# Adaptive-norm transformer layers with three attention types and gated feed-forward blocks

A Trainium2 kernel in raw Bass, and a series of changes to it. Each change is traced through the code, then its result is given.

Each pass of `Fori(0, L)` runs a gated feed-forward block, a mixing block with three kinds of attention, and a second feed-forward block, each scaled and shifted by adaptive-norm columns. Every engine has its own instruction queue, and explicit semaphores with `wait_ge` and `then_inc` order them. The sync queue fills the `raw` weight slots; the scalar queue copies them into `whi` and the vector queue keeps the remainder in `wlo`, while activations are split the same way into `hhi` and `hlo`, so that `three` forms one product from three matmuls. The eight PSUM banks in `PS` are shared under several names, for example `DB` for block outputs, `PROJ` for projections and `TPB` for transposes. A bank passes from its reader back to the tensor queue through counts such as `xn_ready`, `pair_read`, `o_read` and `proj_act`.

## The inputs

The reference program's inputs, by name, type and shape:

~~~text
x: float32 [1, 256, 1024]
c: float32 [1, 1024]
w_ada: float32 [2, 1024, 9216]
b_ada: float32 [2, 9216]
norm_ffn1: float32 [2, 1024]
w_gate1: float32 [2, 1024, 2816]
w_up1: float32 [2, 1024, 2816]
w_down1: float32 [2, 2816, 1024]
norm_mix: float32 [2, 1024]
w_in: float32 [2, 1024, 3656]
qn_a: float32 [2, 64]
kn_a: float32 [2, 64]
qn_c: float32 [2, 64]
kn_c: float32 [2, 64]
g_out: float32 [2, 1024]
w_out: float32 [2, 1024, 1024]
norm_ffn2: float32 [2, 1024]
w_gate2: float32 [2, 1024, 2816]
w_up2: float32 [2, 1024, 2816]
w_down2: float32 [2, 2816, 1024]
~~~

## The kernel

This version passes the check below. Parts that the changes do not touch are left out, as marked.

~~~python
from contextlib import ExitStack
import numpy as np
import concourse.bass as bass
from concourse import mybir
F32 = mybir.dt.float32
F32R = mybir.dt.float32r
BF16 = mybir.dt.bfloat16
I32 = mybir.dt.int32
ALU = mybir.AluOpType
ACT = mybir.ActivationFunctionType
AX_X = mybir.AxisListType.X
P = 128
HD = 64
H_A, H_B, H_C, H_I = 4, 4, 8, 8
DILATIONS = ((128, 1), (512, 4), (2048, 16))
EPS = 1e-6
NEG = -1e30
TAKEN = -3e38
CW = 256
NSLOT = 3
N_MOD = 9
GRP = 4
def slopes():
    n = H_A + H_C
    every = np.exp2(np.float32(-8.0) * np.arange(1, n + 1, dtype=np.float32) / np.float32(n))
    return [float(s) for i, s in enumerate(every) if i % 3 == 2], [float(s) for i, s in enumerate(every) if i % 3 != 2]
def build(nc, x, c, w_ada, b_ada, norm_ffn1, w_gate1, w_up1, w_down1, norm_mix, w_in, qn_a, kn_a, qn_c, kn_c,
          g_out, w_out, norm_ffn2, w_gate2, w_up2, w_down2, out):
    _, S, D = x.shape
    L = w_in.shape[0]
    FF = w_gate1.shape[2]
    KT = D // P
    TT = S // P
    NF = FF // CW
    FT = FF // P
    HALF = 512
    TOPK = min(256, S // 4)
# ... lines 38 to 40 left out
    CHUNKS = [("qi", 0), ("qi", 1), ("ki", 0), ("kc", 0), ("qc", 0), ("vc", 0), ("kb", 0), ("qb", 0),
              ("kc", 1), ("qc", 1), ("ka", 0), ("qa", 0), ("vb", 0), ("vc", 1), ("va", 0)]
    NC = len(CHUNKS)
    NORMED = [n for n, (k, _) in enumerate(CHUNKS) if k in ("ka", "qa", "kc", "qc")]
    GAIN = {"qa": 0, "ka": 1, "qc": 2, "kc": 3}
    OUT_CHUNKS = [(0, 1), (1, 1), (2, 1), (3, 1), (4, 2), (6, 2)]
    U_FFN = (0, NF + NC // NSLOT + len(OUT_CHUNKS) // NSLOT)
    U_IN = NF
    U_OUT = NF + NC // NSLOT
    U_LAYER = U_FFN[1] + NF
    ADA_L = N_MOD * D // CW
    AHEAD = 2 * D // CW
    MID = ADA_L - 3 * NF
    CT = CW // P
    assert MID == 3 and KT * N_MOD == ADA_L * CT
    ADA_PRE = 2
    ADA_TURNS = (NF + 2 + NF, NF + 1)
    wide = lambda w: w.rearrange("l (k p) n -> p (l k) n", p=P)
    v_gate, v_up, v_down = map(wide, (w_gate1, w_up1, w_down1))
    v_gate2, v_up2, v_down2 = map(wide, (w_gate2, w_up2, w_down2))
    v_in, v_out, v_ada = map(wide, (w_in, w_out, w_ada))
    x_v = x.rearrange("b (t p) d -> p (b t) d", p=P)
    out_v = out.rearrange("b (t p) d -> p (b t) d", p=P)
    ctx = ExitStack()
    with ctx:
        def sb(name, shape, dt=F32):
            return ctx.enter_context(nc.sbuf_tensor(name, shape, dt))
        def sem(name):
            return ctx.enter_context(nc.semaphore(name))
        raws = sb("raw", [P, NSLOT, 8 * CW])
        raw = [raws[:, k, :] for k in range(NSLOT)]
        whi = [sb(f"whi{k}", [P, 8 * CW], F32R) for k in range(NSLOT)]
        wlo = [sb(f"wlo{k}", [P, 8 * CW], F32R) for k in range(NSLOT)]
        ada = sb("ada", [P, 2, KT, CW])
        xs = sb("xs", [P, TT, D])
        xn = sb("xn", [P, TT, D])
        hTf = sb("hTf", [P, KT, S])
        hhi = sb("hhi", [P, KT, S], F32R)
        hlo = sb("hlo", [P, KT, S], F32R)
        gate = sb("gate", [P, D])
        room = sb("room", [P, 24, S])
        sqr = sb("sqr", [P, 2, S])
        rqk = sb("rqk", [P, 2, S])
        selb = sb("selb", [P, P + S])
        kiT = sb("kiT", [P, S])
        wi = sb("wi", [P, TT, H_I])
        aliA = sb("aliA", [P, H_A, S])
        aliC = sb("aliC", [P, H_C, S])
        causal = sb("causal", [P, S])
        strictT = sb("strictT", [P, S], BF16)
        ident = sb("ident", [P, P])
        ones = sb("ones", [P, P])
        heads1 = sb("heads1", [P, P])
        upper = sb("upper", [P, P])
        zero16 = sb("zero16", [P, P], BF16)
        LG = [sb(f"LG{k}", [P, 4 * S]) for k in range(2)]
        pT = sb("pT", [P, 3, GRP, P])
        eb = sb("eb", [P, GRP * (S + P)])
        guhi = sb("guhi", [P, 2 * S], F32R)
        gulo = sb("gulo", [P, 2 * S], F32R)
        top8 = sb("top8", [P, 8])
        cT = sb("cT", [P, KT])
        acc = sb("acc", [P, 2, CW])
        modc = sb("modc", [P, (N_MOD + 2) * KT])
        biasL = sb("biasL", [P, N_MOD, KT])
        cols = sb("cols", [P, L, KT, 13])
# ... lines 107 to 123 left out
        GATE_HELD = (0, 3 * D, 0)
        GATE_BIAS = (0, 1, 0)
        pre_ada = [ada[:, :, :, :]] + [raws[:, 0:2, :].rearrange("p a (k n) -> p a k n", k=KT), heads[:, :, :].rearrange("p (a k) n -> p a k n", a=2)] + [ada[:, :, :, :]]
        pre_acc = [acc[:, 0:2, :]] + [w.rearrange("p (a n) -> p a n", a=2) for w in (gate[:, 0:HALF], gate[:, HALF:D], eb[:, 0:HALF])]
        rows = vs[0:N_MOD + 4, :, :]
        score = acc
# ... lines 130 to 146 left out
        PS = [ctx.enter_context(nc.psum_tensor(f"bank{i}", [P, HALF], F32)) for i in range(8)]
        DB = PS[0:4]
        GB, UB0, UB1, SB_ = PS[4], PS[5], PS[6], PS[7]
        PROJ = [PS[0], PS[1], PS[7]]
        EVEN, ODD, SSB, TRB, PVB = PS[3], PS[4], PS[2], PS[5], PS[6]
        CUM = (PS[2], PS[0], PS[1])
# ... lines 153 to 211 left out
        PAIRS = ["rel0", "rel1", "rel2", "C00", "C01", "Z0", "Z1", "C10", "C11", "A0", "A1"]
        SOFT = ["C00", "C01", "C10", "C11", "A0", "A1"]
        TRS = [(s, b) for s in SOFT for b in range(int(s[-1]) + 1)]
        PVS = ["C00", "C01", "C10", "B0", "C11", "B1", "A0", "A1"]
        PAIR_READS = PAIRS[3:]
        TPB = ((PS[4], PS[5]), (PS[6], PS[7]))
        GATES = ((PS[4], PS[5]), (PS[2], PS[3]), (PS[4], PS[5]))
        LATE = ("A1",)
        LOGITS = [LG[0], LG[1], zf[:, GRP * (S + P):KT * S], LG[0], LG[1], eb]
        TR_BANK = [PS[7] if tr in (("C11", 1), ("A1", 0)) else TRB for tr in TRS]
        PV_BANK = [PS[2] if job in ("B0", "B1", "A1") else PVB for job in PVS]
        def last_in_bank(banks, n):
            return max([m + 1 for m in range(n) if banks[m] is banks[n]], default=0)
        def in_pair(job):
            return (PS[0], PS[1]) if job in LATE else (EVEN, ODD)
        def width(job):
            return P * (int(job[-1]) + 1)
        def logits_of(job):
            return LOGITS[SOFT.index(job)][:, 0:GRP * width(job)].rearrange("p (h s) -> p h s", h=GRP)
        def chunk_cols(w, n=CW):
            return w[:, :].rearrange("p (k n) -> p k n", k=8)[:, :, 0:n]
        def at_cols(start, n):
            return slice(start, start + n) if isinstance(start, int) else bass.ds(start, n)
        def turn(l, n):
            return l * U_LAYER + n
        def copied(n):
            return sum(m not in NORMED for m in range(n + 1))
        def nth(l, per_layer, n):
            return l * per_layer + n
        def ada_turn(l, slot, n):
            return ADA_PRE + l * ADA_TURNS[slot] + n
        MODC_PRE = 1
        MODC_L = 4
        ACC_L = NF + MID + NF
        NB = 3
        GROUPS = [H_A * HD, H_B * HD, H_C * HD]
        NN = 4 * TT
        NORM_AT = {0: 0, 1: 1, 3: 2, 2: 3}
        @block.sync
        def _(sp):
            sp.dma_start(cT[:, :], c.rearrange("b (k p) -> p (b k)", p=P), allow_slow_non_contiguous=True).then_inc(c_in, 16)
            sp.dma_start(rows[0:N_MOD, :, :], b_ada.rearrange("l (m d) -> m l d", d=D)).then_inc(rows_in, 16)
            for n, g in enumerate((norm_ffn1, norm_mix, norm_ffn2, g_out)):
                sp.dma_start(rows[N_MOD + n:N_MOD + n + 1, :, :], g.rearrange("(a l) d -> a l d", a=1)).then_inc(rows_in, 16)
            for n, g in enumerate((qn_a, kn_a, qn_c, kn_c)):
                for half in range(2):
                    sp.dma_start(qkg[half * HD:half * HD + HD, :, n], g.rearrange("l p -> p l"),
                                 allow_slow_non_contiguous=True).then_inc(gains_in, 16)
            sp.wait_ge(ada_full[0], 16)
            sp.dma_start(xs[:, :, :], x_v).then_inc(x_in, 16)
            def fill(slot, use, dst, src, waited=False):
                if not waited:
                    sp.wait_ge(split_done[slot], use + 1)
                sp.dma_start(dst, src).then_inc(raw_full[slot], 16)
            def gate_up(use, k0, f0, wg, wu):
                fill(0, use, chunk_cols(raw[0]), wg[:, at_cols(k0, KT), at_cols(f0, CW)])
                fill(1, use, chunk_cols(raw[1]), wu[:, at_cols(k0, KT), at_cols(f0, CW)])
            def down(use, r0, wd):
                fill(2, use, raw[2][:, :].rearrange("p (k n) -> p k n", k=2), wd[:, bass.ds(r0, 2), :])
            def gate_bias(l, n):
                sp.dma_start(LG[GATE_BIAS[n]][:, :], b_ada[bass.ds(l, 1), (3 * n + 2) * D:(3 * n + 3) * D]
                             .rearrange("a d -> (a d)").partition_broadcast(P)).then_inc(bias_full[GATE_BIAS[n]], 16)
            def ffn(l, base, wg, wu, wd, *gates):
                with sp.Fori(0, NF - 1) as i:
                    use, k0, f0, r0 = (sp.snap(v) for v in (turn(l, base) + i, l * KT, i * CW + CW, l * FT + i * 2))
                    down(use, r0, wd)
                    gate_up(sp.snap(use + 1), k0, f0, wg, wu)
                for n in gates:
                    gate_bias(l, n)
                down(turn(l, base) + (NF - 1), sp.snap(l * FT + (NF - 1) * 2), wd)
            sp.wait_ge(acc_ready, 2)
            gate_up(0, 0, 0, v_gate, v_up)
            QA = CHUNKS.index(("qa", 0))
# ... lines 285 to 307 left out
            def fill(slot, turn_, row, col):
                pool.wait_ge(ada_used[slot], turn_)
                pool.dma_start(ada[:, slot, :, :], v_ada[:, row, col]).then_inc(ada_full[slot], 16)
# ... lines 311 to 334 left out
        def _(act):
            act.wait_ge(c_in, 16)
            act.activation(cT[:, :], cT[:, :], ACT.Silu).then_inc(silu_c, 1)
            def split_hi(slot, use, pieces=None):
                act.wait_ge(raw_full[slot], (use + 1) * 16)
                if pieces is None:
                    pieces = [(whi[slot][:, :], raw[slot][:, :])]
                for dst, src in pieces:
                    last = act.activation(dst, src, ACT.Copy)
                last.then_inc(hi_full[slot], 1)
            def root(t, counts):
                act.drain()
                for a, b in ((0, 1),) if len(counts) == 1 else ((0, 2), (2, 3)):
                    act.activation(rs[:, t, a:b], ss[:, t, a:b], ACT.Ln, scale=1.0 / counts[a], bias=eps[:, :])
                act.drain()
                act.activation(rs[:, t, 0:len(counts)], rs[:, t, 0:len(counts)], ACT.Exp, scale=-0.5).then_inc(rs_ready, 1)
# ... lines 351 to 358 left out
            def high_of_h(l, n):
                if n < 3:
                    act.wait_ge(mods_ready, nth(l, NB, n + 1))
                for t in range(TT):
# ... lines 363 to 370 left out
                    act.wait_ge(hTf_ready, nth(l, NN, NORM_AT[n] * TT + t + 1))
                    act.activation(hhi[:, :, t * P:(t + 1) * P], hTf[:, :, t * P:(t + 1) * P], ACT.Copy).then_inc(hhi_ready, 1)
            def ffn_step(l, which, i, ahead, after):
                base = turn(l, U_FFN[which])
                n = nth(l, 2 * NF, which * NF) + i
                act.wait_ge(g_done, n + 1)
                act.activation(silu, GB[:, :], ACT.Silu).then_inc(silu_ready, 1)
                split_hi(2, base + i)
                for ft in range(2):
                    act.wait_ge(gu_ready, n * 2 + ft + 1)
                    act.activation(guhi[:, ft * S:(ft + 1) * S], guf[:, ft * S:(ft + 1) * S], ACT.Copy).then_inc(guhi_ready, 1)
                    if ft == 0 or ahead:
                        split_hi(ft, after + i if ahead else after)
                if not ahead:
                    split_hi(1, after)
            def ffn(l, which, after):
                with act.Fori(0, NF - 1) as i:
                    ffn_step(l, which, i, True, turn(l, U_FFN[which] + 1))
                ffn_step(l, which, NF - 1, False, turn(l, after))
                act.preload_act_table_set("natural_log_exp_and_others")
            def mix_split(l, n):
# ... lines 392 to 399 left out
            def evacuate(l, n):
                kind, part = CHUNKS[n]
                bank = PROJ[n % 3]
                act.wait_ge(proj_done, nth(l, NC, n + 1))
                if n in NORMED:
                    act.activation(sqr[:, :, :], bank[:, :].rearrange("p (a s) -> p a s", a=2), ACT.Square).then_inc(sq_ready, 1)
                    return
                both = bank[:, :].rearrange("p (a s) -> p a s", a=2)
                if kind == "qi":
                    last = act.activation(qk1[:, 2 * part:2 * part + 2, :], both, ACT.Copy)
                elif kind == "ki":
                    act.activation(kiT[:, :], bank[:, 0:S], ACT.Copy)
                    last = act.activation(wi[:, :, :], bank[:, S:S + TT * H_I].rearrange("p (t h) -> p t h", t=TT), ACT.Copy)
                elif kind in ("qb", "kb"):
# ... lines 414 to 440 left out
            def copy_pT(l, job, *blocks):
                for b in blocks:
                    n = TRS.index((job, b))
                    act.wait_ge(tr_done, nth(l, len(TRS), n + 1))
                    act.activation(pT[:, n % 3, :, :], TR_BANK[n][:, :].rearrange("p (h t) -> p h t", h=GRP), ACT.Copy).then_inc(pT_ready, 1)
# ... lines 446 to 453 left out
            def stick_exps(l):
                for j in range(3):
                    act.wait_ge(zc_ready, nth(l, 3, j + 1))
                    part = z1 if j == 2 else z0[:, 2 * j:2 * j + 2, :]
                    act.activation(part, part, ACT.Exp).then_inc(a_ready, 1)
# ... lines 459 to 519 left out
        def _(dve):
# ... lines 521 to 578 left out
            def weigh_ada(turns, slots, sums):
                for slot, n in zip(slots, turns):
                    dve.wait_ge(ada_full[slot], n * 16)
                weigh_rows(sums, ada[:, slots[0]:slots[-1] + 1, :, :])
                for slot in slots:
                    dve.drain().then_inc(ada_used[slot], 1)
            def weigh_mid(l, m):
                sums = acc[:, m:m + 1, :] if m < 2 else held[:, 0:CW].rearrange("p (a n) -> p a n", a=1)
                weigh_ada([ada_turn(l, m % 2, NF + m // 2 + 1)], [m % 2], sums)
            def read_modc(done, dst, bank):
                dve.wait_ge(modc_done, done)
                return dve.tensor_copy(dst, bank)
            def open_gate(l, n):
                dve.wait_ge(bias_full[GATE_BIAS[n]], 16 * (l + 1 if n == 1 else nth(l, 2, n // 2 + 1)))
                dve.wait_ge(gate_done, nth(l, NB, n + 1))
                for half in range(2):
                    cut = slice(half * HALF, (half + 1) * HALF)
                    last = dve.tensor_tensor(gate[:, cut], GATES[n][half][:, :], LG[GATE_BIAS[n]][:, cut], ALU.add)
                last.then_inc(gate_read, 1)
# ... lines 598 to 604 left out
            def refine(l, n, t, groups, counts):
# ... lines 606 to 614 left out
                src = xs if n < 3 else xn
                for cut, g in (((0, HALF), 0), ((HALF, D), 0)) if n < 3 else (((0, 256), 0), ((256, 512), 1), ((512, D), 2)):
                    last = dve.tensor_scalar(xn[:, t, cut[0]:cut[1]], src[:, t, cut[0]:cut[1]], rs[:, t, g:g + 1], tn[:, t, g:g + 1], ALU.mult, ALU.mult)
                    if cut[1] in (HALF, D):
                        last.then_inc(xn_ready, 1)
            def transposed(l, n, gain, shift):
                for t in range(TT):
                    dve.wait_ge(tp_done, nth(l, 4 * 2 * TT, (NORM_AT[n] * TT + t) * 2 + 2))
                    bank = TPB[t][1]
                    for k in range(4):
                        last = dve.tensor_scalar(hTf[:, 4 + k, t * P:(t + 1) * P], bank[:, k * P:(k + 1) * P], gain[:, 4 + k:5 + k],
                                                 None if shift is None else shift[:, 4 + k:5 + k], ALU.mult,
                                                 **({} if shift is None else {"op1": ALU.add}))
                    last.then_inc(hTf_ready, 1)
                for t in range(TT):
                    dve.wait_ge(hhi_ready, nth(l, NN, NORM_AT[n] * TT + t + 1))
                    tok = slice(t * P, (t + 1) * P)
                    dve.tensor_tensor(hlo[:, :, tok], hTf[:, :, tok], hhi[:, :, tok].bitcast(F32), ALU.subtract).then_inc(h_ready, 1)
            def modulation(l, n, sums):
                dve.drain()
# ... lines 635 to 639 left out
            def boundary(l, n):
                for t in range(TT):
                    refine(l, n, t, 1, [D])
                    if n == 1 and t == 0:
                        modulation(l, 1, PS[6][:, 0:2 * KT])
                transposed(l, n, modA, modB)
            def residual(l, n):
# ... lines 647 to 649 left out
                for t in range(TT):
                    dve.wait_ge(d_done, nth(l, NB * TT, n * TT + t + 1))
                    for half in range(2):
                        cut = slice(half * HALF, (half + 1) * HALF)
                        dve.tensor_tensor(xn[:, t, cut], DB[2 * t + half][:, :], gate[:, cut], ALU.mult)
                    dve.drain()
                    if n == 1:
                        dve.tensor_tensor(xs[:, t, :], xs[:, t, :], xn[:, t, :], ALU.add).then_inc(x_ready, 1)
                    else:
                        dve.scalar_tensor_tensor(xs[:, t, :], xn[:, t, :], 0.5, xs[:, t, :], ALU.mult, ALU.add).then_inc(x_ready, 1)
            def ffn_step(l, which, i, ahead, after):
                base = turn(l, U_FFN[which])
                n = nth(l, 2 * NF, which * NF) + i
                if which == 0:
                    weigh_ada([ada_turn(l, k, i + 1) for k in range(2)], [0, 1],
                              held[:, at_cols(i * (2 * CW), 2 * CW)].rearrange("p (a n) -> p a n", a=2))
                else:
                    weigh_ada([ada_turn(l, 0, NF + 2 + i + 1)], [0], held[:, at_cols(i * CW + CW, CW)].rearrange("p (a n) -> p a n", a=1))
                dve.wait_ge(hi_full[2], base + i + 1)
                dve.tensor_tensor(wlo[2][:, 0:D], raw[2][:, 0:D], whi[2][:, 0:D].bitcast(F32), ALU.subtract)
                dve.wait_ge(silu_ready, n + 1)
                for ft in range(2):
                    cut = slice(ft * S, (ft + 1) * S)
                    dve.wait_ge(u_done, n * 2 + ft + 1)
                    dve.tensor_tensor(guf[:, cut], silu[:, cut], (UB0, UB1)[ft][:, 0:S], ALU.mult).then_inc(gu_ready, 1)
                    dve.wait_ge(guhi_ready, n * 2 + ft + 1)
                    dve.tensor_tensor(gulo[:, cut], guf[:, cut], guhi[:, cut].bitcast(F32), ALU.subtract).then_inc(gulo_ready, 1)
                    if ft == 0:
                        dve.tensor_tensor(wlo[2][:, D:2 * D], raw[2][:, D:2 * D], whi[2][:, D:2 * D].bitcast(F32), ALU.subtract).then_inc(split_done[2], 1)
                split_lo(0, after + i if ahead else after)
                if ahead:
                    split_lo(1, after + i)
            def ffn(l, which, after):
                with dve.Fori(0, NF - 1) as i:
                    ffn_step(l, which, i, True, turn(l, U_FFN[which] + 1))
                ffn_step(l, which, NF - 1, False, turn(l, after))
                residual(l, 2 * which)
            def mix_split(l, n):
                slot = n % NSLOT
# ... lines 689 to 703 left out
            def weigh(l, j):
# ... lines 705 to 709 left out
                for h in range(n_heads):
                    head = h + (4 if j == 2 else 0)
                    src = LG[j % 2][:, (h % 2) * HALF + (h // 2) * w:(h % 2) * HALF + (h // 2 + 1) * w]
                    if head == 0:
                        last = dve.tensor_scalar(sc, src, wi[:, t, 0:1], None, ALU.mult)
# ... lines 715 to 729 left out
            def select(t):
                w = P * (t + 1)
                dve.tensor_scalar(selb[:, t * P:t * P + w], score[:, t, 0:w], TAKEN, NEG, ALU.not_equal, ALU.mult)
                dve.drain()
            def logits(l, job):
# ... lines 735 to 740 left out
                if j >= 3:
                    dve.wait_ge(tr_done, nth(l, len(TRS), TRS.index((SOFT[j - 3], int(SOFT[j - 3][-1]))) + 1))
                for odd_, bank in enumerate((even, odd)):
                    last = dve.scalar_tensor_tensor(lg[:, odd_::2, :], bank[:, 0:2 * w].rearrange("p (h s) -> p h s", h=2), HD ** -0.5,
                                                    bias[:, odd_::2, S - w:S], ALU.mult, ALU.add)
                last.then_inc(pair_read, 1)
                dve.drain()
                if job[0] == "A":
                    t = int(job[-1])
                    dve.tensor_tensor(lg, lg, selb[:, t * P:t * P + w].unsqueeze(1).to_broadcast([P, GRP, w]), ALU.add)
                    dve.drain()
                dve.tensor_reduce(mx[:, j, :], lg, AX_X, ALU.max)
                dve.drain()
                dve.tensor_scalar(mx[:, j, :], mx[:, j, :], -1.0, None, ALU.mult).then_inc(logits_ready, 1)
            def read_out(l, job):
# ... lines 756 to 767 left out
                else:
                    dve.tensor_tensor(dst.rearrange("p (h d) -> p h d", h=GRP), src.rearrange("p (h d) -> p h d", h=GRP),
                                      rsm[:, j, :].unsqueeze(2).to_broadcast([P, GRP, HD]), ALU.mult).then_inc(o_read, 1)
            def stick_logits(l, st):
                z = (z0, z1)[st]
                w = S - st * P
                dve.wait_ge(pair_done, nth(l, len(PAIRS), PAIRS.index(f"Z{st}") + 1))
                for odd_, bank in enumerate((EVEN, ODD)):
                    last = dve.scalar_tensor_tensor(z[:, odd_::2, :], bank[:, 0:2 * w].rearrange("p (h s) -> p h s", h=2), HD ** -0.5,
                                                    strictT[:, 0:w].unsqueeze(1).to_broadcast([P, 2, w]), ALU.mult, ALU.add)
                last.then_inc(pair_read, 1)
            def softplus(l, st):
                z, e = ((z0, e0), (z1, e1))[st]
                dve.wait_ge(ln_ready, nth(l, 2, st + 1))
                dve.scalar_tensor_tensor(e, z, 0.0, e, ALU.max, ALU.add).then_inc(log1m_ready, 1)
            def minus_cum(l):
                for j in range(3):
                    part = z1 if j == 2 else z0[:, 2 * j:2 * j + 2, :]
                    dve.wait_ge(cum_done, nth(l, 3, j + 1))
                    dve.tensor_tensor(part, part, CUM[j][:, :].rearrange("p (h s) -> p h s", h=4 if j == 2 else 2), ALU.subtract).then_inc(zc_ready, 1)
# ... lines 788 to 798 left out
            with dve.Fori(0, L) as l:
# ... lines 800 to 808 left out
                for n in range(NC + 1):
# ... lines 810 to 813 left out
                    if n == 0:
                        open_gate(l, 1)
                        off = 6 * KT
                        read_modc(MODC_PRE + nth(l, MODC_L, 2), modc[:, off:off + 12], PS[1][:, 0:12]).then_inc(modc_read, 1)
                    if n in (1, 2):
                        weigh_mid(l, n - 1)
# ... lines 820 to 882 left out
                ffn(l, 1, U_LAYER)
                read_modc(MODC_PRE + nth(l, MODC_L, 4), modc[:, N_MOD * KT:(N_MOD + 2) * KT], PS[6][:, 0:2 * KT])
        @block.tensor
        def _(pe):
            pe.wait_ge(tables, 1)
            pe.wait_ge(rows_in, 5 * 16)
            for l in range(L):
                for k in range(KT):
                    o = (l * KT + k) * 13
                    last = pe.transpose(PS[0][:, o:o + 13], rows[:, l, k * P:(k + 1) * P], ident[0:13, 0:13])
            last.then_inc(cols_done, 1)
            def three(ps, l_hi, l_lo, r_hi, r_lo, first, last):
                pe.matmul(ps, l_hi, r_hi, start=first, stop=False)
                pe.matmul(ps, l_hi, r_lo, start=False, stop=False)
                return pe.matmul(ps, l_lo, r_hi, start=False, stop=last)
            def sum_ada(ready, slots, bank, at_=0, sums=acc):
                pe.wait_ge(acc_ready, ready)
                for slot in slots:
                    for j in range(CT):
                        last = pe.matmul(bank[:, at_:at_ + 1], sums[:, slot, j * P:(j + 1) * P], ones[:, 0:1], start=True, stop=True)
                        at_ += 1
                return last
            def sum_held(ready, at_, count, bank):
                pe.wait_ge(acc_ready, ready)
                for j in range(count):
                    last = pe.matmul(bank[:, j:j + 1], held[:, at_ + j * P:at_ + (j + 1) * P], ones[:, 0:1], start=True, stop=True)
                last.then_inc(modc_done, 1)
            def spread_gate(l, n, *halves):
                pe.wait_ge(acc_ready, nth(l, ACC_L, AHEAD // 2 + (2, NF, NF + MID + 3)[n]))
                for half in halves:
                    at_ = GATE_HELD[n] + half * HALF
                    last = pe.matmul(GATES[n][half][:, :], ones[:, :], held[:, at_:at_ + HALF], start=True, stop=True)
                if halves[-1] == 1:
                    last.then_inc(gate_done, 1)
            def keep_running(bank, count):
                for _ in range(count):
                    pe.matmul(bank[:, :], zero16[:, :], zero16[:, :].unsqueeze(1).to_broadcast([P, HALF // P, P]), start=True, stop=True)
            def turn_h(l, n):
                if n:
                    keep_running(PS[3] if n == 3 else PS[7], 12)
                for t in range(TT):
                    for half in range(2):
                        pe.wait_ge(xn_ready, nth(l, 2 * NN, (NORM_AT[n] * TT + t) * 2 + half + 1))
                        for k in range(4):
                            kk = half * 4 + k
                            last = pe.transpose(TPB[t][half][:, k * P:(k + 1) * P], xn[:, t, kk * P:(kk + 1) * P], ident[:, :])
                        last.then_inc(tp_done, 1)
            def wait_high(l, n, t=TT - 1):
                pe.wait_ge(hhi_ready, nth(l, NN, NORM_AT[n] * TT + t + 1))
            def wait_low(l, n, t=TT - 1):
                pe.wait_ge(h_ready, nth(l, NN, NORM_AT[n] * TT + t + 1))
            def by_high(l, n, ps, wh, wl):
                for k in range(KT):
                    pe.matmul(ps, wh[:, k, :], hhi[:, k, :], start=k == 0, stop=False)
                    pe.matmul(ps, wl[:, k, :], hhi[:, k, :], start=False, stop=False)
                wait_low(l, n)
                for k in range(KT):
                    last = pe.matmul(ps, wh[:, k, :], hlo[:, k, :], start=False, stop=k == KT - 1)
                return last
            def ffn_step(l, which, i, is_last):
                use = turn(l, U_FFN[which]) + i
                n = nth(l, 2 * NF, which * NF) + i
                pe.wait_ge(split_done[0], use + 2)
                wh, wl = chunk_cols(whi[0]), chunk_cols(wlo[0])
                for ft in range(2):
                    last = by_high(l, 2 * which, GB[:, ft * S:(ft + 1) * S], wh[:, :, ft * P:(ft + 1) * P], wl[:, :, ft * P:(ft + 1) * P])
                last.then_inc(g_done, 1)
                pe.wait_ge(split_done[1], use + 2)
                wh, wl = chunk_cols(whi[1]), chunk_cols(wlo[1])
                for ft in range(2):
                    for k in range(KT):
                        last = three((UB0, UB1)[ft][:, 0:S], wh[:, k, ft * P:(ft + 1) * P], wl[:, k, ft * P:(ft + 1) * P],
                                     hhi[:, k, :], hlo[:, k, :], k == 0, k == KT - 1)
                    last.then_inc(u_done, 1)
                if is_last:
                    pe.wait_ge(silu_ready, n + 1)
                    spread_gate(l, 2 * which, 0)
                def down(ft, t, close):
                    tok = slice(ft * S + t * P, ft * S + (t + 1) * P)
                    for half in range(2):
                        w = slice(ft * D + half * HALF, ft * D + (half + 1) * HALF)
                        last = three(DB[2 * t + half][:, :], guhi[:, tok], gulo[:, tok], whi[2][:, w], wlo[2][:, w], False, close)
                    return last
                pe.wait_ge(gulo_ready, n * 2 + 1)
                if is_last:
                    spread_gate(l, 2 * which, 1)
                    down(0, 0, False)
                else:
                    for t in range(TT):
                        down(0, t, False)
                pe.wait_ge(split_done[2], use + 2)
                pe.wait_ge(gulo_ready, n * 2 + 2)
                if is_last:
                    down(1, 0, True).then_inc(d_done, 1)
                    down(0, 1, False)
                    down(1, 1, True).then_inc(d_done, 1)
                else:
                    for t in range(TT):
                        down(1, t, False)
            def ffn(l, which):
                keep_running(DB[0], 8)
                for b in range(4):
                    if b == 3:
                        wait_high(l, 2 * which)
                    pe.matmul(DB[b][:, :], zero16[:, :], zero16[:, :].unsqueeze(1).to_broadcast([P, HALF // P, P]), start=True, stop=False)
                with pe.Fori(0, NF - 1) as i:
                    ffn_step(l, which, i, False)
                ffn_step(l, which, NF - 1, True)
            def project(l, n):
                kind, part = CHUNKS[n]
                slot = n % NSLOT
                bank = PROJ[n % 3]
                pe.wait_ge(split_done[slot], turn(l, U_IN + n // NSLOT) + 2)
                if n >= 3:
                    if n - 3 in NORMED:
                        pe.wait_ge(proj_dve, nth(l, len(NORMED), NORMED.index(n - 3) + 1))
                    else:
                        pe.wait_ge(proj_act, nth(l, NC - len(NORMED), copied(n - 3)))
                elif n == 1:
                    pe.wait_ge(modc_read, l + 1)
                wh, wl = chunk_cols(whi[slot]), chunk_cols(wlo[slot])
                if kind[0] == "v":
                    for t in range(TT):
                        tok = slice(t * P, (t + 1) * P)
                        for k in range(KT):
                            last = three(bank[:, t * CW:(t + 1) * CW], hhi[:, k, tok], hlo[:, k, tok], wh[:, k, :], wl[:, k, :], k == 0, k == KT - 1)
                else:
                    for ct in range(1 if kind == "ki" else 2):
                        if n == 0:
                            last = by_high(l, 1, bank[:, ct * S:(ct + 1) * S], wh[:, :, ct * P:(ct + 1) * P], wl[:, :, ct * P:(ct + 1) * P])
                            continue
                        for k in range(KT):
                            cut = slice(ct * P, (ct + 1) * P)
                            last = three(bank[:, ct * S:(ct + 1) * S], wh[:, k, cut], wl[:, k, cut], hhi[:, k, :], hlo[:, k, :], k == 0, k == KT - 1)
                    if kind == "ki":
                        for t in range(TT):
                            tok = slice(t * P, (t + 1) * P)
                            for k in range(KT):
                                last = three(bank[:, S + t * H_I:S + (t + 1) * H_I], hhi[:, k, tok], hlo[:, k, tok],
                                             wh[:, k, P:P + H_I], wl[:, k, P:P + H_I], k == 0, k == KT - 1)
                last.then_inc(proj_done, 1)
            def sum_squares(l, n):
                j = NORMED.index(n)
                pe.wait_ge(sq_ready, nth(l, len(NORMED), j + 1))
                if j >= 1:
                    pe.wait_ge(rqk_ready, nth(l, len(NORMED), j))
                pe.matmul(SSB[:, :].rearrange("p (a s) -> p a s", a=2), heads1[:, :], sqr[:, :, :], start=True, stop=True).then_inc(ssq_done, 1)
            def pair(l, job, products):
                j = PAIRS.index(job)
# ... lines 1032 to 1038 left out
                for n, (head, lhsT, rhs, w) in enumerate(products):
                    bank = in_pair(job)[head % 2]
                    last = pe.matmul(bank[:, (n // 2) * w:(n // 2 + 1) * w], lhsT, rhs, start=True, stop=True)
                last.then_inc(pair_done, 1)
            def head_rows(h):
                return slice((h % 2) * HD, (h % 2 + 1) * HD)
# ... lines 1045 to 1064 left out
            def stick(l, st):
                if st == 0:
                    pe.wait_ge(proj_act, nth(l, NC - len(NORMED), copied(7)))
                pair(l, f"Z{st}", [(h, kbT[head_rows(h), h // 2, st * P:(st + 1) * P], qbT[head_rows(h), h // 2, st * P:S], S - st * P)
                                   for h in range(GRP)])
            def cumulate(l):
# ... lines 1071 to 1073 left out
                for j in range(2):
                    hs = slice(2 * j, 2 * j + 2)
                    both = CUM[j][:, :].rearrange("p (h s) -> p h s", h=2)
                    pe.matmul(both, upper[:, :], e0[:, hs, :], start=True, stop=False)
                    pe.matmul(both[:, :, P:S], ones[:, :], e1[:, hs, :], start=False, stop=True).then_inc(cum_done, 1)
                pe.matmul(CUM[2][:, :].rearrange("p (h s) -> p h s", h=4), upper[:, :], e1, start=True, stop=True).then_inc(cum_done, 1)
            def turn_probs(l, job, *blocks):
                j = SOFT.index(job)
                lg = logits_of(job)
                pe.wait_ge(exps_ready, nth(l, len(SOFT), j + 1))
                for b in blocks:
                    n = TRS.index((job, b))
                    if last_in_bank(TR_BANK, n):
                        pe.wait_ge(pT_ready, nth(l, len(TRS), last_in_bank(TR_BANK, n)))
                    elif n:
                        pe.wait_ge(proj_act, nth(l, NC - len(NORMED), NC - len(NORMED)))
                    for h in range(GRP):
                        last = pe.transpose(TR_BANK[n][:, h * P:(h + 1) * P], lg[:, h, b * P:(b + 1) * P], ident[:, :])
                    last.then_inc(tr_done, 1)
            def values(l, job):
                t = int(job[-1])
                n = PVS.index(job)
                if job[0] == "B":
                    pe.wait_ge(a_ready, nth(l, 3, 3))
                    off = H_A * HD
                    probs = lambda b, h: z1[:, h, :] if b == 1 else z0[:, h, t * P:(t + 1) * P]
                else:
                    pe.wait_ge(pT_ready, nth(l, len(TRS), TRS.index((job, t)) + 1))
                    off = 0 if job[0] == "A" else (H_A + H_B) * HD + int(job[1]) * GRP * HD
                    probs = lambda b, h: pT[:, TRS.index((job, b)) % 3, h, :]
                if last_in_bank(PV_BANK, n):
                    pe.wait_ge(o_read, nth(l, len(PVS), last_in_bank(PV_BANK, n)))
                for h in range(GRP):
                    for b in range(t + 1):
                        last = pe.matmul(PV_BANK[n][:, h * HD:(h + 1) * HD], probs(b, h), vs[:, b, off + h * HD:off + (h + 1) * HD],
                                         start=(b == 0), stop=(b == t))
                last.then_inc(pv_done, 1)
# ... lines 1111 to 1113 left out
            with pe.Fori(0, L) as l:
                turn_h(l, 0)
                ffn(l, 0)
                sum_held(nth(l, ACC_L, AHEAD // 2 + 6), D, 2 * KT, PS[6])
                turn_h(l, 1)
                spread_gate(l, 1, 0, 1)
                sum_held(nth(l, ACC_L, AHEAD // 2 + NF), 4 * D, 12, PS[1])
                wait_high(l, 1)
                for n in range(NC):
# ... lines 1123 to 1135 left out
                        stick(l, n - 8)
                    if n == 9:
                        turn_probs(l, "C00", 0)
                    if n == 10:
                        values(l, "C00")
                        turn_probs(l, "C01", 0)
                    if n == 11:
                        attend(l, "C10")
                        turn_probs(l, "C01", 1)
                    if n == 12:
                        values(l, "C01")
                        attend(l, "C11")
                    if n == 13:
                        turn_probs(l, "C10", 0)
                        attend(l, "A0")
                        cumulate(l)
                values(l, "C10")
                attend(l, "A1")
                turn_probs(l, "C11", 0, 1)
                values(l, "B0")
                values(l, "C11")
                turn_probs(l, "A0", 0)
                values(l, "B1")
                values(l, "A0")
                turn_probs(l, "A1", 0, 1)
                values(l, "A1")
                turn_h(l, 3)
                keep_running(DB[0], 8)
                for n, (k0, nk) in enumerate(OUT_CHUNKS):
                    slot = n % NSLOT
                    pe.wait_ge(split_done[slot], turn(l, U_OUT + n // NSLOT) + 2)
                    if n == 0:
                        for low in (False, True):
                            for t in range(TT):
                                (wait_low if low else wait_high)(l, 3, t)
                                tok = slice(t * P, (t + 1) * P)
                                for half in range(2):
                                    w = slice(half * HALF, (half + 1) * HALF)
                                    if low:
                                        last = pe.matmul(DB[2 * t + half][:, :], hlo[:, 0, tok], whi[slot][:, w], start=False, stop=False)
                                    else:
                                        pe.matmul(DB[2 * t + half][:, :], hhi[:, 0, tok], whi[slot][:, w], start=True, stop=False)
                                        pe.matmul(DB[2 * t + half][:, :], hhi[:, 0, tok], wlo[slot][:, w], start=False, stop=False)
                        last.then_inc(out_done, 1)
                        continue
                    for t in range(TT):
                        for k in range(nk):
                            kt = k0 + k
                            tok = slice(t * P, (t + 1) * P)
                            for half in range(2):
                                w = slice(k * D + half * HALF, k * D + (half + 1) * HALF)
                                last = three(DB[2 * t + half][:, :], hhi[:, kt, tok], hlo[:, kt, tok], whi[slot][:, w], wlo[slot][:, w],
                                             False, kt == KT - 1)
                        if n == len(OUT_CHUNKS) - 1:
                            last.then_inc(d_done, 1)
# ... lines 1191 to 1193 left out
                ffn(l, 1)
                sum_held(nth(l, ACC_L, AHEAD // 2 + NF + MID + NF), D, 2 * KT, PS[6])
_INS = ['x', 'c', 'w_ada', 'b_ada', 'norm_ffn1', 'w_gate1', 'w_up1', 'w_down1', 'norm_mix', 'w_in', 'qn_a', 'kn_a',
        'qn_c', 'kn_c', 'g_out', 'w_out', 'norm_ffn2', 'w_gate2', 'w_up2', 'w_down2']
def kernel(**inputs):
# ... lines 1199 to 1201 left out
    from concourse.bass_utils import run_bass_kernel_spmd as _run
    nc = _bacc.Bacc("TRN2", target_bir_lowering=False, num_devices=1)
    arrays, args = {}, []
    for name in _INS:
        a = _np.ascontiguousarray(inputs[name])
        arrays[f"in_{name}_dram"] = a
        args.append(nc.dram_tensor(f"in_{name}_dram", a.shape, _mybir.dt.from_np(a.dtype), kind="ExternalInput").ap())
    shape = inputs["x"].shape
    args.append(nc.dram_tensor("out_0_dram", shape, _mybir.dt.float32, kind="ExternalOutput").ap())
# ... lines 1211 to 1214 left out
~~~

## The check

Each version is built for the chip and then run in the instruction-level simulator with its race detector on. The run must end, and the outputs must be finite and agree with the reference within bounds. A version can fail by a data race (a PSUM bank conflict among them), a semaphore race, a deadlock, NaN or inf, wrong values, a read of memory that it has not written, or a refusal by the build. The simulator fills memory that was never written with NaN and refuses most reads of bytes that still belong to an earlier tile.

## Change 1, to the kernel above

~~~diff
--- before.py
+++ after.py
@@ -980,7 +980,6 @@
                     for t in range(TT):
                         down(1, t, False)
             def ffn(l, which):
-                keep_running(DB[0], 8)
                 for b in range(4):
                     if b == 3:
                         wait_high(l, 2 * which)
@@ -1160,7 +1159,6 @@
                 turn_probs(l, "A1", 0, 1)
                 values(l, "A1")
                 turn_h(l, 3)
-                keep_running(DB[0], 8)
                 for n, (k0, nk) in enumerate(OUT_CHUNKS):
                     slot = n % NSLOT
                     pe.wait_ge(split_done[slot], turn(l, U_OUT + n // NSLOT) + 2)
~~~

The change deletes both `keep_running(DB[0], 8)` calls, at the head of the tensor queue's `ffn` and after `turn_h(l, 3)`. Two things are to be checked: whether the first remaining matmul into `DB[0]` at each site opens the bank with `start=True`, and whether every earlier reader of `PS[0]` is finished, by waits that stay, before that matmul writes it.

In `ffn` the matmul that now comes first writes `DB[b][:, :]` with `b` at 0, all 512 columns, with `start=True, stop=False`. After `turn_h(l, 3)` the output loop enters at `n == 0` with `low` False and `t` 0. Its first matmul into `DB[0]` takes `hhi[:, 0, tok], whi[slot][:, w], start=True, stop=False`, again 512 columns. The Trainium skill's PSUM page says that such a matmul clears the bank's written-bits and overwrites, so each later `start=False` adds to fresh values.

`keep_running` is a `for` loop around `pe.matmul`; it holds no `wait_ge` and no `then_inc`. Every wait queued ahead of it therefore stays ahead of both openers, and the second opener also follows `split_done` and `wait_high`. One reader of `PS[0]` is `minus_cum`, through `CUM[1]`: its subtraction raises `zc_ready`, `stick_exps` waits for that and raises `a_ready`, and `values(l, "B0")` waits for `a_ready` at `3*l + 3`, ahead of `turn_h(l, 3)`. The deleted matmuls wrote the same bank earlier in the same queue, behind the same waits, so every reader that they had to follow is one that the openers follow too. The deletion takes away writes and no fence.

Verdict: it passes the check.

Result: the version passed the check.

## Change 2, to the kernel above

~~~diff
--- before.py
+++ after.py
@@ -75,8 +75,8 @@
         xs = sb("xs", [P, TT, D])
         xn = sb("xn", [P, TT, D])
         hTf = sb("hTf", [P, KT, S])
-        hhi = sb("hhi", [P, KT, S], F32R)
-        hlo = sb("hlo", [P, KT, S], F32R)
+        both_h = sb("both_h", [P, KT, 2, S], F32R)
+        hhi, hlo = both_h[:, :, 0, :], both_h[:, :, 1, :]
         gate = sb("gate", [P, D])
         room = sb("room", [P, 24, S])
         sqr = sb("sqr", [P, 2, S])
~~~

The change replaces the separate tensors `hhi` and `hlo` by two interleaved views of one tensor, `both_h`. Two things are to be checked: whether every use of `hhi` and `hlo`, the `bitcast(F32)` reads included, accepts a view and addresses the intended elements, and whether the scalar queue's writes of `hhi` and the vector queue's writes of `hlo` stay on disjoint bytes under `hhi_ready` and `h_ready`.

The printed uses index three dimensions: `hhi[:, :, t * P:(t + 1) * P]`, `hhi[:, k, :]`, `hlo[:, 0, tok]`. Indexing a view again is already done with `raw`, whose entries `raws[:, k, :]` are used as `raw[slot][:, :]`. `.bitcast(F32)` is applied to the slice `hhi[:, :, tok]`, and both types have 4 bytes. With `KT` 8 and `S` 256, row `k` of `hhi` starts at element 512k of a partition and row `k` of `hlo` at 512k + 256. The last axis keeps unit step, so each matmul operand is one contiguous run.

In bytes, the scalar queue writes 1024 at 2048k and the vector queue 1024 at 2048k + 1024, which share none. `transposed` waits for `hhi_ready` before its subtraction reads `hhi`, and raises `h_ready`, on which `wait_low` holds the tensor queue. The next `hhi` copy waits for `hTf_ready`, raised behind `tp_done`, which transposes raise after the old operands' matmuls. The Trainium skill's TensorE page says that matmuls complete in program order, so old values are consumed first.

Verdict: it passes the check.

Result: the version passed the check.

## Change 3, on top of change 1

~~~diff
--- before.py
+++ after.py
@@ -914,12 +914,7 @@
                     last = pe.matmul(GATES[n][half][:, :], ones[:, :], held[:, at_:at_ + HALF], start=True, stop=True)
                 if halves[-1] == 1:
                     last.then_inc(gate_done, 1)
-            def keep_running(bank, count):
-                for _ in range(count):
-                    pe.matmul(bank[:, :], zero16[:, :], zero16[:, :].unsqueeze(1).to_broadcast([P, HALF // P, P]), start=True, stop=True)
             def turn_h(l, n):
-                if n:
-                    keep_running(PS[3] if n == 3 else PS[7], 12)
                 for t in range(TT):
                     for half in range(2):
                         pe.wait_ge(xn_ready, nth(l, 2 * NN, (NORM_AT[n] * TT + t) * 2 + half + 1))
~~~

The change deletes the function `keep_running` and its call at the head of `turn_h`. Two things are to be checked: whether no call of `keep_running` remains anywhere in the tensor queue's code, and whether every later read of `PS[3]` and `PS[7]` depends only on columns that other matmuls or transposes write, with no need of the zeros or written-bits those calls left.

The printed tensor queue has the name `keep_running` in four places: the `def`, the call in `turn_h`, the head of `ffn`, and the line after `turn_h(l, 3)`. The version it starts from has dropped the last two, and the diff removes the `def` and the call in `turn_h` together. `ffn` opens its four banks with matmuls that name `zero16` directly.

For a nonzero `n` other than 3 the call wrote `PS[7]`, which is `TPB[1][1]`. There four transposes of 128 columns replace all 512 before the `tp_done` that `transposed` awaits; the same `pe.transpose` fills `PS[5]`, which was never zeroed in `turn_h`. As `PROJ[2]`, the bank is opened by `k == 0`: for `ki`, columns 0 to 255 and 256 to 271, exactly those that `evacuate` copies.

For `n == 3` the call wrote `PS[3]`. The output loop next opens it as `DB[3]` with `start=True` over 512 columns, ahead of `d_done`. As `EVEN`, `pair` writes it with `start=True, stop=True`, and `stick_logits` reads columns `0:2 * w`, which the four products of `stick` fill. As `GATES[1][1]`, `spread_gate` writes all 512 columns with `start=True`. Where `TR_BANK` names `PS[7]`, four transposes of 128 columns again fill it before `copy_pT` reads it. None of these reads needs the zeros, and the deleted loop held no wait.

Verdict: it passes the check.

Result: the version passed the check.
